# Depthwise convolution accumulators for five channel blocks moved into a dedicated PSUM bank, with the PSUM banks divided again among the tags

A Trainium2 kernel in Tile, reviewed for correctness before it was run.

## The reference

~~~python
import jax, jax.numpy as jnp
from jax import lax
import numpy as np
D_MODEL = 1024
BATCH = 1
SEQ = 512
DEPTH = 1
N_Q_HEADS = 16
N_KV_HEADS = 2
HEAD_DIM = 64
Q_PER_KV = N_Q_HEADS // N_KV_HEADS
WINDOW = 128
BLOCK = 128
ROPE_THETA = 500000.0
ROPE_DIM = HEAD_DIM // 4
ATTN_W = N_Q_HEADS * HEAD_DIM
KV_W = N_KV_HEADS * HEAD_DIM
CONV_CH = D_MODEL
CONV_WIDTH = 31
D_FF = 2816
PLE_DIM = 256
EPS = 1e-6
NEG_INF = -1e30
SPLIT_SIZES = (ATTN_W, KV_W, KV_W, 2 * CONV_CH, 2 * D_MODEL)
D_IN = sum(SPLIT_SIZES)
kernel_name = "hybrid_swa_sink_conformer_conv_macaron_ple"
def rmsnorm(x, g):
    xf = x.astype(jnp.float32)
    y = xf * lax.rsqrt(jnp.mean(xf * xf, axis=-1, keepdims=True) + EPS) * g.astype(jnp.float32)
    return y.astype(x.dtype)
def layernorm(x, g, b):
    xf = x.astype(jnp.float32)
    mu = jnp.mean(xf, axis=-1, keepdims=True)
    xc = xf - mu
    var = jnp.mean(xc * xc, axis=-1, keepdims=True)
    y = xc * lax.rsqrt(var + EPS) * g.astype(jnp.float32) + b.astype(jnp.float32)
    return y.astype(x.dtype)
def swiglu(h, w_gu, w_down):
    g, u = jnp.split(h @ w_gu, 2, axis=-1)
    return (jax.nn.silu(g) * u) @ w_down
def partial_rope(t, cos, sin):
    half = ROPE_DIM // 2
    t1 = t[..., :half]
    t2 = t[..., half:ROPE_DIM]
    rot = jnp.concatenate([t1 * cos - t2 * sin, t2 * cos + t1 * sin], axis=-1)
    return jnp.concatenate([rot.astype(t.dtype), t[..., ROPE_DIM:]], axis=-1)
def rope_tables(seq):
    inv_freq = ROPE_THETA ** (-jnp.arange(0, ROPE_DIM, 2, dtype=jnp.float32) / ROPE_DIM)
    ang = jnp.arange(seq, dtype=jnp.float32)[:, None] * inv_freq[None, :]
    return jnp.cos(ang)[None, :, None, :], jnp.sin(ang)[None, :, None, :]
def sliding_window_attention(q, k, v, sinks):
    B, S = q.shape[0], q.shape[1]
    nb = S // BLOCK
    qb = q.reshape(B, nb, BLOCK, N_KV_HEADS, Q_PER_KV, HEAD_DIM)
    def band(t):
        tb = t.reshape(B, nb, BLOCK, N_KV_HEADS, HEAD_DIM)
        prev = jnp.concatenate([jnp.zeros_like(tb[:, :1]), tb[:, :-1]], axis=1)
        return jnp.concatenate([prev, tb], axis=2)
    kb, vb = band(k), band(v)
    scale = HEAD_DIM ** -0.5
    s = jnp.einsum('bnqhgd,bnkhd->bnhgqk', qb, kb,
                   preferred_element_type=jnp.float32) * scale
    qi = jnp.arange(BLOCK)[:, None]
    kj = jnp.arange(2 * BLOCK)[None, :]
    delta = qi + BLOCK - kj
    kpos = jnp.arange(nb)[:, None, None] * BLOCK + kj[None] - BLOCK
    valid = (delta >= 0) & (delta < WINDOW) & (kpos >= 0)
    s = jnp.where(valid[None, :, None, None], s, NEG_INF)
    sink = sinks.astype(jnp.float32).reshape(N_KV_HEADS, Q_PER_KV)[None, None, :, :, None, None]
    m = jnp.maximum(jnp.max(s, axis=-1, keepdims=True), sink)
    pr = jnp.exp(s - m)
    denom = jnp.sum(pr, axis=-1, keepdims=True) + jnp.exp(sink - m)
    o = jnp.einsum('bnhgqk,bnkhd->bnqhgd', pr / denom, vb.astype(jnp.float32))
    return o.reshape(B, S, ATTN_W).astype(q.dtype)
def causal_depthwise_conv(u, w_dw, b_dw):
    up = jnp.pad(u, ((0, 0), (CONV_WIDTH - 1, 0), (0, 0)))
    y = lax.conv_general_dilated(up, w_dw[:, None, :], window_strides=(1,), padding='VALID',
                                 dimension_numbers=('NWC', 'WIO', 'NWC'),
                                 feature_group_count=CONV_CH)
    return y + b_dw
def setup_inputs(seed: int = 0) -> dict:
    key = jax.random.key(seed)
    ks = jax.random.split(key, 32)
    def nrm(k, shape, scale):
        return jax.random.normal(k, shape, jnp.float32) * scale
    def gain(k, shape):
        return 1.0 + 0.05 * jax.random.normal(k, shape, jnp.float32)
    L = DEPTH
    return {
        "x": nrm(ks[0], (BATCH, SEQ, D_MODEL), 1.0),
        "p": nrm(ks[1], (DEPTH, BATCH, SEQ, PLE_DIM), 1.0),
        "ffn1_norm": gain(ks[2], (L, D_MODEL)),
        "ffn1_wgu": nrm(ks[3], (L, D_MODEL, 2 * D_FF), D_MODEL ** -0.5),
        "ffn1_wdown": nrm(ks[4], (L, D_FF, D_MODEL), D_FF ** -0.5),
        "mix_norm": gain(ks[5], (L, D_MODEL)),
        "w_in": nrm(ks[6], (L, D_MODEL, D_IN), D_MODEL ** -0.5),
        "q_norm": gain(ks[7], (L, HEAD_DIM)),
        "k_norm": gain(ks[8], (L, HEAD_DIM)),
        "sinks": nrm(ks[9], (L, N_Q_HEADS), 0.5),
        "attn_proj": nrm(ks[10], (L, ATTN_W, D_MODEL), ATTN_W ** -0.5),
        "dw_w": nrm(ks[11], (L, CONV_WIDTH, CONV_CH), CONV_WIDTH ** -0.5),
        "dw_b": nrm(ks[12], (L, CONV_CH), 0.02),
        "conv_ln_g": gain(ks[13], (L, CONV_CH)),
        "conv_ln_b": nrm(ks[14], (L, CONV_CH), 0.02),
        "conv_proj": nrm(ks[15], (L, CONV_CH, D_MODEL), CONV_CH ** -0.5),
        "w_out": nrm(ks[16], (L, D_MODEL, D_MODEL), D_MODEL ** -0.5),
        "ffn2_norm": gain(ks[17], (L, D_MODEL)),
        "ffn2_wgu": nrm(ks[18], (L, D_MODEL, 2 * D_FF), D_MODEL ** -0.5),
        "ffn2_wdown": nrm(ks[19], (L, D_FF, D_MODEL), D_FF ** -0.5),
        "ple_proj": nrm(ks[20], (L, PLE_DIM, D_MODEL), PLE_DIM ** -0.5),
        "ple_norm": gain(ks[21], (L, D_MODEL)),
        "ple_gate_norm": gain(ks[22], (L, D_MODEL)),
        "ple_gate_w": nrm(ks[23], (L, D_MODEL, D_MODEL), D_MODEL ** -0.5),
    }
def reference(x, p, ffn1_norm, ffn1_wgu, ffn1_wdown, mix_norm, w_in, q_norm, k_norm, sinks,
              attn_proj, dw_w, dw_b, conv_ln_g, conv_ln_b, conv_proj, w_out,
              ffn2_norm, ffn2_wgu, ffn2_wdown, ple_proj, ple_norm, ple_gate_norm, ple_gate_w):
    B, S = x.shape[0], x.shape[1]
    cos, sin = rope_tables(S)
    offs = np.cumsum((0,) + SPLIT_SIZES)
    for i in range(DEPTH):
        x = x + 0.5 * swiglu(rmsnorm(x, ffn1_norm[i]), ffn1_wgu[i], ffn1_wdown[i])
        h = rmsnorm(x, mix_norm[i])
        z = h @ w_in[i]
        zq, zk, zv, zc, zg = [z[..., offs[j]:offs[j + 1]] for j in range(len(SPLIT_SIZES))]
        q = rmsnorm(zq.reshape(B, S, N_Q_HEADS, HEAD_DIM), q_norm[i])
        k = rmsnorm(zk.reshape(B, S, N_KV_HEADS, HEAD_DIM), k_norm[i])
        v = zv.reshape(B, S, N_KV_HEADS, HEAD_DIM)
        q = partial_rope(q, cos, sin)
        k = partial_rope(k, cos, sin)
        a = sliding_window_attention(q, k, v, sinks[i]) @ attn_proj[i]
        ca, cb = jnp.split(zc, 2, axis=-1)
        u = ca * jax.nn.sigmoid(cb)
        u = causal_depthwise_conv(u, dw_w[i], dw_b[i])
        c = jax.nn.silu(layernorm(u, conv_ln_g[i], conv_ln_b[i])) @ conv_proj[i]
        ga, gb = jnp.split(zg, 2, axis=-1)
        merged = jax.nn.sigmoid(ga) * a + jax.nn.sigmoid(gb) * c
        x = x + merged @ w_out[i]
        x = x + 0.5 * swiglu(rmsnorm(x, ffn2_norm[i]), ffn2_wgu[i], ffn2_wdown[i])
        e = rmsnorm(p[i] @ ple_proj[i], ple_norm[i])
        gate = jax.nn.sigmoid(rmsnorm(x, ple_gate_norm[i]) @ ple_gate_w[i])
        x = x + gate * e
    return x
_drawn_inputs = setup_inputs
def setup_inputs(seed=0):
    import zlib
    import numpy as np
    out = dict(_drawn_inputs(seed))
    spreads = {}
    factors = {'ffn1_norm': 2.785,
     'mix_norm': 2.999,
     'q_norm': 8.0,
     'k_norm': 8.0,
     'sinks': 59.437,
     'dw_b': 4.876,
     'conv_ln_g': 3.26,
     'conv_ln_b': 8.0,
     'ffn2_norm': 3.318,
     'ple_gate_norm': 53.808,
     'ple_norm': 8.0}
    for name, (base, spread) in spreads.items():
        noise = np.random.default_rng([zlib.crc32(name.encode()), seed]).standard_normal(out[name].shape)
        drawn = base * np.exp(spread * noise) if base else spread * noise
        out[name] = __import__('jax').numpy.asarray(drawn.astype(out[name].dtype))
    for name, factor in factors.items():
        out[name] = (out[name] * factor).astype(out[name].dtype)
    return out
~~~

## The kernel before

This version passed the check below.

~~~python
from contextlib import ExitStack
import concourse.bass as bass
import concourse.tile as tile
from concourse import mybir
from concourse._compat import with_exitstack
from concourse.masks import make_identity
F32 = mybir.dt.float32
F32R = mybir.dt.float32r
I32 = mybir.dt.int32
AF = mybir.ActivationFunctionType
ALU = mybir.AluOpType
AX = mybir.AxisListType
P = 128
S = 512
NT = S // P
D = 1024
KD = D // P
FF = 2816
KF = FF // P
NH = 16
NKV = 2
HD = 64
NPAIR = NH // 2
W = 128
TAPS = 31
PAD = TAPS - 1
PLE = 256
KP = PLE // P
EPS = 1e-6
PIECE = 1024
ORDER = """
a0 K0 b0 a1 b1 Q0 A0 a2 a3 b2 A1 E0 V0 b3 A2 E1 Q1 V1 a4 A3 b4 E2 E3 a5 A4 E4
b5 V2 A5 V3 a6 E5 a7 b6 A6 V4 b7 g0 g1 A7 g2 g3 V5 h0 E6 g4 V6 g5 g6 E7 h1 V7
g7 p0 h2 p1 p2 L0 p3 p4 p5 p6 p7 h3 h4 h5 h6 h7
"""
@with_exitstack
def hybrid_layer(ctx: ExitStack, tc: tile.TileContext, a: dict, out: bass.AP):
    nc = tc.nc
    const = ctx.enter_context(tc.tile_pool(name="const", bufs=1))
    wraw = ctx.enter_context(tc.tile_pool(name="wraw", bufs=3))
    wspl = ctx.enter_context(tc.tile_pool(name="wspl", bufs=3))
    act = ctx.enter_context(tc.tile_pool(name="act", bufs=1))
    tmp = ctx.enter_context(tc.tile_pool(name="tmp", bufs=6))
    small = ctx.enter_context(tc.tile_pool(name="small", bufs=4))
    psum = ctx.enter_context(tc.tile_pool(name="psum", bufs=4, space=bass.MemoryType.PSUM))
    def ps_tile(name):
        return psum.tile([P, S], F32, tag="ps", name=name, bufs=8 - NPF)
    def pf_tile(name):
        return psum.tile([P, S], F32, tag="pf", name=name, bufs=NPF)
    def ftile(name):
        return act.tile([P, S], F32, tag="a", name=name, bufs=NBIG)
    def rtile(name):
        return act.tile([P, S], F32R, tag="a", name=name, bufs=NBIG)
    NBIG = 60
    NPF = 4
    def ttile(name):
        return tmp.tile([P, S], F32, tag="t", name=name)
    ident = const.tile([P, P], F32, name="ident")
    make_identity(nc, ident)
    ones = const.tile([P, P], F32, name="ones")
    nc.vector.memset(ones, 1.0)
    def cload(key, shape):
        t = const.tile(shape, F32, name=f"c_{key}")
        nc.sync.dma_start(t, a[key])
        return t
    def split_into(hi, lo, src, scale=None, eng=nc.vector):
        if scale is None:
            nc.scalar.activation(hi, src, AF.Copy)
            eng.tensor_tensor(lo, src, hi.bitcast(F32), op=ALU.subtract)
        else:
            nc.scalar.activation(hi, src, AF.Copy, scale=scale)
            nc.vector.scalar_tensor_tensor(
                lo, src, scale, hi.bitcast(F32), op0=ALU.mult, op1=ALU.subtract
            )
    def split(name, src, scale=None):
        hi, lo = rtile(f"{name}_h"), rtile(f"{name}_l")
        split_into(hi, lo, src, scale)
        return hi, lo
    def piece(src, eng=nc.vector):
        n = src.shape[1]
        raw = wraw.tile([P, PIECE], F32, tag="raw", name="raw")
        hi = wspl.tile([P, PIECE], F32R, tag="hi", name="whi")
        lo = wspl.tile([P, PIECE], F32R, tag="lo", name="wlo")
        nc.sync.dma_start(raw[:, 0:n], src)
        split_into(hi[:, 0:n], lo[:, 0:n], raw[:, 0:n], eng=eng)
        return hi, lo
    def mm3(ps, w, x, start, stop):
        nc.tensor.matmul(ps, w[1], x[0], start=start, stop=False)
        nc.tensor.matmul(ps, w[0], x[0], start=False, stop=False)
        nc.tensor.matmul(ps, w[0], x[1], start=False, stop=stop)
    def part(w, s):
        return w[0][:, s], w[1][:, s]
    def rsqrt(name, v, n):
        y = small.tile([P, n], F32, tag=f"y{n}", name=f"{name}_y", bufs=2 if n > 8 else 4)
        h = small.tile([P, n], F32, tag=f"h{n}", name=f"{name}_h", bufs=2)
        nc.vector.tensor_single_scalar(
            h.bitcast(I32), v.bitcast(I32), 1, op=ALU.logical_shift_right
        )
        nc.vector.tensor_scalar(
            y.bitcast(I32), h.bitcast(I32), -1, 0x5F3759DF, op0=ALU.mult, op1=ALU.add
        )
        nc.vector.tensor_scalar(h, v, -0.5, None, op0=ALU.mult)
        for _ in range(3):
            b = small.tile([P, n], F32, tag=f"b{n}", name=f"{name}_b", bufs=2)
            nc.vector.tensor_tensor(b, y, y, op=ALU.mult)
            nc.vector.tensor_tensor(b, b, h, op=ALU.mult)
            nc.vector.scalar_tensor_tensor(y, b, 1.5, y, op0=ALU.add, op1=ALU.mult)
        return y
    def colsum(name, acc):
        ps = ps_tile(f"{name}_cs")
        for t in range(NT):
            nc.tensor.matmul(
                ps[:, t : t + 1], acc[:, t * P : (t + 1) * P], ones[:, 0:1], start=True, stop=True
            )
        return ps[:, 0:NT]
    def mean_rstd(name, acc, n):
        ps = colsum(name, acc)
        v = small.tile([P, NT], F32, tag="v", name=f"{name}_v")
        nc.vector.tensor_scalar(v, ps, 1.0 / n, EPS, op0=ALU.mult, op1=ALU.add)
        return rsqrt(name, v, NT)
    def spread(name, r):
        dg = tmp.tile([P, NT, P], F32, tag="t", name=f"{name}_dg")
        nc.vector.tensor_tensor(
            dg,
            ident.unsqueeze(1).broadcast_to([P, NT, P]),
            r.unsqueeze(2).broadcast_to([P, NT, P]),
            op=ALU.mult,
        )
        ps = ps_tile(f"{name}_sp")
        nc.tensor.matmul(ps, ones, dg.rearrange("p t q -> p (t q)"), start=True, stop=True)
        rb = tmp.tile([P, S], F32, tag="rb", name=f"{name}_rb", bufs=3)
        nc.scalar.copy(rb, ps)
        return rb
    class SumSq:
        def __init__(self, name):
            self.name = name
            self.acc = tmp.tile([P, S], F32, tag="acc", name=f"{name}_acc", bufs=2)
            self.n = 0
        def add(self, v, on_act=False):
            to = self.acc if self.n == 0 else ttile(f"{self.name}_sq{self.n}")
            if on_act:
                nc.scalar.activation(to, v, AF.Square)
            else:
                nc.gpsimd.tensor_tensor(to, v, v, op=ALU.mult)
            if self.n:
                nc.gpsimd.tensor_tensor(self.acc, self.acc, to, op=ALU.add)
            self.n += 1
    g_all = const.tile([P, 8, KD], F32, name="g_all")
    nc.scalar.dma_start(g_all, a["gains"])
    g_ffn1, g_mix, g_ffn2, g_gate, g_ple, dwb, lng, lnb = (g_all[:, i] for i in range(8))
    xt = const.tile([P, KD, S], F32, name="xt")
    x = [xt[:, k] for k in range(KD)]
    h = []
    ss = SumSq("n1")
    first = None
    for k in range(KD):
        nc.sync.dma_start(x[k], a["xT"][k])
        if k % 4 == 0:
            first_raw = wraw.tile([P, PIECE], F32, tag="raw", name=f"rawf{k}")
            first_hi = wspl.tile([P, PIECE], F32R, tag="hi", name=f"whif{k}")
            first_lo = wspl.tile([P, PIECE], F32R, tag="lo", name=f"wlof{k}")
            first = (first or []) + [(first_hi, first_lo)]
        s = slice((k % 4) * 256, (k % 4) * 256 + 256)
        nc.sync.dma_start(first_raw[:, s], a["wgu1"][k // 4][:, s])
        split_into(first_hi[:, s], first_lo[:, s], first_raw[:, s])
        h.append(split(f"h1_{k}", x[k], g_ffn1[:, k : k + 1]))
        ss.add(x[k], on_act=True)
    masks = qcs = kcs = gqk = sinks = dww = None
    def consts():
        nonlocal masks, qcs, kcs, gqk, sinks, dww
        masks = cload("masks", [P, 2, 2 * W])
        cs = ttile("cs")[:, 0 : NT * 32].rearrange("p (t i d) -> p t i d", t=NT, i=2)
        nc.sync.dma_start(cs, a["cs"])
        gq = cload("gq", [P, HD])
        gk = cload("gk", [P, HD])
        sinks = cload("sinks", [P, NH])
        dww = cload("dww", [P, KD, TAPS])
        def table(name, g):
            tab = const.tile([P, NT, 2, 16], F32, name=name)
            for i, src, dst in ((0, 0, 0), (0, 8, 8), (1, 8, 0), (1, 0, 8)):
                nc.gpsimd.tensor_tensor(
                    tab[:, :, i, dst : dst + 8],
                    cs[:, :, i, dst : dst + 8],
                    g[:, src : src + 8].unsqueeze(1).broadcast_to([P, NT, 8]),
                    op=ALU.mult,
                )
            return tab
        qcs, kcs = table("qcs", gq), table("kcs", gk)
        gqk = const.tile([P, HD - 16], F32, name="gqk")
        nc.gpsimd.tensor_tensor(gqk, gq[:, 16:HD], gk[:, 16:HD], op=ALU.mult)
    def ffn(tag, wgu, wdown, h, ss, first, after):
        rb = None
        acts = []
        for i in range(KF):
            if i == 0 and first is not None:
                ws = first
            else:
                ws = [piece(wgu[2 * i + kh]) for kh in range(2)]
            pg, pu = pf_tile(f"{tag}_g{i}"), ps_tile(f"{tag}_u{i}")
            for k in range(KD):
                w = ws[k // 4]
                c = (k % 4) * 256
                for j, ps in enumerate((pg, pu)):
                    mm3(ps, part(w, slice(c + j * P, c + (j + 1) * P)), h[k], k == 0, k == KD - 1)
            if rb is None:
                r = mean_rstd(f"{tag}_n", ss.acc, D)
                rb = spread(f"{tag}_n", r)
            if i == 1 and first is not None:
                consts()
            g = ttile(f"{tag}_gs{i}")
            nc.vector.tensor_tensor(g, pg, rb, op=ALU.mult)
            nc.scalar.activation(g, g, AF.Silu)
            u = ttile(f"{tag}_us{i}")
            nc.vector.tensor_tensor(u, pu, rb, op=ALU.mult)
            nc.vector.tensor_tensor(u, u, g, op=ALU.mult)
            acts.append(split(f"{tag}_a{i}", u))
        for o in range(KD):
            ps = pf_tile(f"{tag}_d{o}")
            for k0 in range(0, KF, 8):
                kn = min(8, KF - k0)
                w = piece(wdown[o][:, k0 * P : (k0 + kn) * P])
                for k in range(k0, k0 + kn):
                    mm3(ps, part(w, slice((k - k0) * P, (k - k0 + 1) * P)), acts[k], k == 0, k == KF - 1)
            nc.vector.scalar_tensor_tensor(x[o], ps, 0.5, x[o], op0=ALU.mult, op1=ALU.add)
            after(o)
    def next_norm(tag, gain):
        h, ss = [], SumSq(f"{tag}_ss")
        def after(o):
            h.append(split(f"{tag}_h{o}", x[o], gain[:, o : o + 1]))
            ss.add(x[o])
        return h, ss, after
    h2, ss2, after = next_norm("mix", g_mix)
    ffn("f1", a["wgu1"], a["wd1"], h, ss, first, after)
    def proj(tag, w_piece, h, nk=KD, off=0, bank=None):
        ps = (bank or pf_tile)(tag)
        for k in range(nk):
            c = off + k * P
            mm3(ps, part(w_piece, slice(c, c + P)), h[k], k == 0, k == nk - 1)
        return ps
    us, ys, pas = [None] * KD, [None] * KD, [None] * KD
    def conv_in(c):
        pas[c] = proj(f"ca{c}", piece(a["wzc"][2 * c]), h2)
    def conv_gate(c):
        pb = proj(f"cb{c}", piece(a["wzc"][2 * c + 1]), h2)
        sg = ttile(f"sg{c}")
        nc.vector.tensor_tensor(sg, pb, rb2, op=ALU.mult)
        nc.scalar.activation(sg, sg, AF.Sigmoid)
        nc.gpsimd.tensor_tensor(sg, sg, rb2, op=ALU.mult)
        us[c] = ftile(f"u{c}")
        nc.vector.tensor_tensor(us[c], pas[c], sg, op=ALU.mult)
        with tc.high_priority(offset=-800):
            conv(c)
    def conv(c):
        u = us[c]
        ys[c] = y = ftile(f"y{c}")
        nc.vector.tensor_scalar(
            y, u, dww[:, c, PAD:TAPS], dwb[:, c : c + 1], op0=ALU.mult, op1=ALU.add
        )
        for d in range(1, TAPS):
            wk = dww[:, c, PAD - d : TAPS - d]
            yd, ud = y[:, d:S], u[:, 0 : S - d]
            if c in (0, 2, 4):
                t = tmp.tile([P, S], F32, tag="ct", name=f"ct{c}_{d}", bufs=2)[:, 0 : S - d]
                nc.scalar.activation(t, ud, AF.Copy, scale=wk)
                nc.gpsimd.tensor_tensor(yd, yd, t, op=ALU.add)
            else:
                nc.vector.scalar_tensor_tensor(yd, ud, wk, yd, op0=ALU.mult, op1=ALU.add)
    def heads_rsqrt(tag, zs, n, scale):
        v = small.tile([P, NT * n], F32, tag=f"hv{n}", name=f"{tag}_v", bufs=2)
        for t, z3 in enumerate(zs):
            sq = tmp.tile([P, n, HD], F32, tag="t", name=f"{tag}_sq{t}")
            nc.gpsimd.tensor_tensor(sq, z3, z3, op=ALU.mult)
            nc.vector.reduce_sum(v[:, t * n : (t + 1) * n], sq, axis=AX.X)
        c = 1.0 / scale**2
        nc.vector.tensor_scalar(v, v, c / HD, c * EPS, op0=ALU.mult, op1=ALU.add)
        r = rsqrt(tag, v, NT * n)
        return [r[:, t * n : (t + 1) * n] for t in range(NT)]
    def rope(tag, z3, n, tab, t):
        w = tmp.tile([P, n, 16], F32, tag="rope", name=f"{tag}_w", bufs=2)
        cos = tab[:, t, 0].unsqueeze(1).broadcast_to([P, n, 16])
        for d in (0, 8):
            sin = tab[:, t, 1, d : d + 8].unsqueeze(1).broadcast_to([P, n, 8])
            nc.gpsimd.tensor_tensor(w[:, :, d : d + 8], z3[:, :, 8 - d : 16 - d], sin, op=ALU.mult)
        nc.gpsimd.tensor_tensor(z3[:, :, 0:16], z3[:, :, 0:16], cos, op=ALU.mult)
        nc.gpsimd.tensor_tensor(z3[:, :, 0:16], z3[:, :, 0:16], w, op=ALU.add)
    def token_major(tag, pieces, kper, n):
        per = S // n
        banks = [pf_tile(f"{tag}b{b}") for b in range(NT // per)]
        pss = [banks[t % len(banks)][:, (t // len(banks)) * n :][:, 0:n] for t in range(NT)]
        ws = {}
        for t0 in range(0, NT, len(banks)):
            for i, src in enumerate(pieces):
                w = ws[i] = ws[i] if i in ws else piece(src)
                for kk in range(kper):
                    k = i * kper + kk
                    wk = part(w, slice(kk * n, (kk + 1) * n))
                    for t in range(t0, t0 + len(banks)):
                        xk = part(h2[k], slice(t * P, (t + 1) * P))
                        mm3(pss[t], xk, wk, k == 0, k == KD - 1)
        return pss
    kT = [rtile(f"kT{i}") for i in range(2)]
    vp = [act.tile([P, 2, 3, HD], F32R, tag="a", name=f"v{t}", bufs=NBIG) for t in range(NT)]
    def keys_values():
        pss = token_major("kv", [a["wkv"][i] for i in range(2)], 4, 2 * P)
        norm2()
        k3s = []
        for t in range(NT):
            z = ftile(f"zkv{t}")[:, 0 : 2 * P]
            nc.scalar.activation(z, pss[t], AF.Copy, scale=r2k[:, t : t + 1])
            nc.vector.memset(vp[t].bitcast(F32)[:, :, 1], 0.0)
            z4 = z.rearrange("p (b d) -> p b d", d=HD)
            split_into(vp[t][:, 0, 0::2], vp[t][:, 1, 0::2], z4[:, 2:4])
            k3s.append(z4[:, 0:2])
        rk = heads_rsqrt("k", k3s, NKV, 1.0)
        for t, k3 in enumerate(k3s):
            nc.vector.tensor_tensor(k3, k3, rk[t].unsqueeze(2).broadcast_to([P, NKV, HD]), op=ALU.mult)
            rest = k3[:, :, 16:HD]
            nc.gpsimd.tensor_tensor(rest, rest, gqk.unsqueeze(1).broadcast_to([P, NKV, HD - 16]), op=ALU.mult)
            rope(f"k{t}", k3, NKV, kcs, t)
            pt = ps_tile(f"kTp{t}")
            nc.tensor.transpose(pt[:, 0:P], k3.rearrange("p h d -> p (h d)"), ident)
            s = slice(t * P, (t + 1) * P)
            split_into(kT[0][:, s], kT[1][:, s], pt[:, 0:P])
    zq, rq = {}, {}
    def queries(g):
        pss = token_major(f"q{g}_", [a["wq"][4 * g + i] for i in range(4)], 2, S)
        for t in range(NT):
            z = zq[g, t] = ftile(f"zq{g}_{t}")
            nc.scalar.activation(z, pss[t], AF.Copy, scale=r2k[:, t : t + 1])
        z3s = [zq[g, t].rearrange("p (h d) -> p h d", d=HD) for t in range(NT)]
        rq[g] = heads_rsqrt(f"q{g}", z3s, 8, HD**-0.5)
        for t in range(NT):
            rope(f"q{g}_{t}", z3s[t], 8, qcs, t)
    oF = [ftile(f"oF{j}") for j in range(NPAIR)]
    state = {}
    def scores(g, t):
        pt = ps_tile(f"qTp{g}_{t}")
        for j in range(4):
            nc.tensor.transpose(pt[:, j * P : (j + 1) * P], zq[g, t][:, j * P : (j + 1) * P], ident)
        qT = split(f"qT{g}_{t}", pt)
        nk = W if t == 0 else 2 * W
        k0 = max(0, t - 1) * P
        s = [
            act.tile([P, 2, 2 * W], F32, tag="a", name=f"s{g}_{t}_{i}", bufs=NBIG) for i in range(4)
        ]
        m = small.tile([P, 8], F32, tag="m", name=f"m{g}_{t}")
        sk = small.tile([P, 8], F32, tag="sk", name=f"sk{g}_{t}")
        nc.gpsimd.tensor_copy(
            sk.rearrange("p (h j) -> p h j", h=2),
            sinks.rearrange("p (h j) -> p h j", h=2)[:, :, 4 * g : 4 * g + 4],
        )
        mask = masks[:, min(t, 1), 0:nk]
        for hh in range(2):
            rows = slice(hh * HD, (hh + 1) * HD)
            for jj in range(2):
                ps = ps_tile(f"sc{g}_{t}_{hh}_{jj}").rearrange("p (j k) -> p j k", j=2)
                i0 = hh * 2 + jj
                for jl in range(2):
                    j = 2 * jj + jl
                    q = [qT[i][rows, j * P : (j + 1) * P] for i in range(2)]
                    kk = [kT[i][rows, k0 : k0 + nk] for i in range(2)]
                    mm3(ps[:, jl, 0:nk], q, kk, True, True)
                    i = 2 * i0 + jl
                    nc.vector.tensor_tensor_reduce(
                        s[i0][:, jl, 0:nk], ps[:, jl, 0:nk], mask, rq[g][t][:, 2 * j + hh : 2 * j + hh + 1],
                        sk[:, i : i + 1], ALU.add, ALU.max, m[:, i : i + 1],
                    )
        state[g, t] = s, m, sk, nk
    def softmax(g, t):
        s, m, sk, nk = state[g, t]
        es = small.tile([P, 8], F32, tag="es", name=f"es{g}_{t}")
        nc.vector.tensor_tensor(es, sk, m, op=ALU.subtract)
        nc.scalar.activation(es, es, AF.Exp)
        nm = small.tile([P, 8], F32, tag="nm", name=f"nm{g}_{t}")
        nc.vector.tensor_scalar(nm, m, -1.0, None, op0=ALU.mult)
        den = small.tile([P, 8], F32, tag="den", name=f"den{g}_{t}")
        for i in range(8):
            si = s[i // 2][:, i % 2, 0:nk]
            nc.scalar.activation(si, si, AF.Exp, bias=nm[:, i : i + 1], accum_out=den[:, i : i + 1])
        nc.vector.tensor_tensor(den, den, es, op=ALU.add)
        nc.vector.reciprocal(den, den)
        for i in range(8):
            si = s[i // 2][:, i % 2, 0:nk]
            if i in (6, 7):
                nc.scalar.activation(si, si, AF.Copy, scale=den[:, i : i + 1])
            else:
                nc.gpsimd.tensor_scalar(si, si, den[:, i : i + 1], 1.0, op0=ALU.mult, op1=ALU.mult)
    def values(g, t):
        s, _, _, nk = state[g, t]
        k0 = max(0, t - 1) * P
        parts = []
        for hh in range(2):
            for c in range(nk // W):
                pt = ps_tile(f"pT{g}_{t}_{hh}_{c}")
                for j in range(4):
                    nc.tensor.transpose(
                        pt[:, j * P : (j + 1) * P],
                        s[hh * 2 + j // 2][:, j % 2, c * W : (c + 1) * W],
                        ident,
                    )
                parts.append((hh, c, split(f"p{g}_{t}_{hh}_{c}", pt)))
        po = ps_tile(f"o{g}_{t}")
        for n, (hh, c, pr) in enumerate(parts):
            v = vp[k0 // P + c]
            vv = [v[:, i, hh : hh + 2].rearrange("p a d -> p (a d)") for i in range(2)]
            mm3(po, vv, pr, n == 0, n == len(parts) - 1)
        for j in range(4):
            nc.scalar.copy(oF[4 * g + j][:, t * P : (t + 1) * P], po[:, j * P : (j + 1) * P])
    sga = [None] * KD
    def attn_gate(o):
        pg = proj(f"ga{o}", piece(a["wzg"][2 * o], eng=nc.gpsimd), h2)
        sg = sga[o] = ftile(f"sga{o}")
        nc.vector.tensor_tensor(sg, pg, rb2, op=ALU.mult)
        nc.scalar.activation(sg, sg, AF.Sigmoid)
    r2k = const.tile([P, NT], F32, name="r2k")
    rb2 = None
    def norm2():
        nonlocal rb2
        r2 = mean_rstd("mix_n", ss2.acc, D)
        nc.vector.tensor_copy(r2k, r2)
        rb2 = spread("mix_n", r2)
    oT, mas = [], [None] * KD
    def attn_proj(o):
        if o == 0:
            oT.extend(split(f"oT{j}", oF[j]) for j in range(NPAIR))
        pa = proj(f"ap{o}", piece(a["wap"][o]), oT)
        nc.vector.tensor_tensor(sga[o], pa, sga[o], op=ALU.mult)
        mas[o] = sga[o]
    sgb = [None] * KD
    def conv_out_gate(o):
        pg = proj(f"gb{o}", piece(a["wzg"][2 * o + 1], eng=nc.gpsimd), h2)
        sg = sgb[o] = ftile(f"sgb{o}")
        nc.vector.tensor_tensor(sg, pg, rb2, op=ALU.mult)
        nc.scalar.activation(sg, sg, AF.Sigmoid)
    cv = []
    def conv_norm():
        acc = tmp.tile([P, S], F32, tag="acc", name="ln_acc", bufs=2)
        for c in range(KD):
            if c == 1:
                nc.gpsimd.tensor_tensor(acc, ys[0], ys[1], op=ALU.add)
            elif c > 1:
                nc.gpsimd.tensor_tensor(acc, acc, ys[c], op=ALU.add)
        mu = small.tile([P, NT], F32, tag="mu", name="ln_mu")
        nc.vector.tensor_scalar(mu, colsum("ln_m", acc), 1.0 / D, None, op0=ALU.mult)
        mub = spread("ln_m", mu)
        ssl = SumSq("ln_v")
        for c in range(KD):
            nc.vector.tensor_tensor(ys[c], ys[c], mub, op=ALU.subtract)
            ssl.add(ys[c], on_act=True)
        rbl = spread("ln_v", mean_rstd("ln_v", ssl.acc, D))
        for c in range(KD):
            nc.vector.tensor_tensor(ys[c], ys[c], rbl, op=ALU.mult)
            nc.scalar.activation(
                ys[c], ys[c], AF.Silu, bias=lnb[:, c : c + 1], scale=lng[:, c : c + 1]
            )
            cv.append(split(f"cv{c}", ys[c]))
    steps = {
        "K": lambda n: keys_values(),
        "Q": queries,
        "a": conv_in,
        "b": conv_gate,
        "g": attn_gate,
        "p": attn_proj,
        "h": conv_out_gate,
        "L": lambda n: conv_norm(),
        "A": lambda n: scores(n // NT, n % NT),
        "E": lambda n: softmax(n // NT, n % NT),
        "V": lambda n: values(n // NT, n % NT),
    }
    for step in ORDER.split():
        steps[step[0]](int(step[1:]))
    mg = []
    for o in range(KD):
        pc = proj(f"cp{o}", piece(a["wcp"][o]), cv)
        nc.vector.tensor_tensor(sgb[o], pc, sgb[o], op=ALU.mult)
        nc.vector.tensor_tensor(mas[o], mas[o], sgb[o], op=ALU.add)
        mg.append(split(f"mg{o}", mas[o]))
    h3, ss3, after = next_norm("f2", g_ffn2)
    for o in range(KD):
        ps = proj(f"wo{o}", piece(a["wout"][o]), mg)
        nc.vector.tensor_tensor(x[o], ps, x[o], op=ALU.add)
        after(o)
    h4, ss4, after4 = next_norm("pg", g_gate)
    pin = []
    def after(o):
        after4(o)
        if o == KD - 3:
            for k in range(KP):
                t = ttile(f"pin{k}")
                nc.sync.dma_start(t, a["pT"][k])
                pin.append(split(f"pin{k}", t))
    ffn("f2", a["wgu2"], a["wd2"], h3, ss3, None, after)
    rb4 = None
    es = []
    sse = SumSq("ple")
    for i in range(2):
        w = piece(a["wple"][i])
        for j in range(4):
            ps = proj(f"e{4 * i + j}", w, pin, KP, j * KP * P, bank=(pf_tile, ps_tile)[j % 2])
            if i + j == 0:
                rb4 = spread("pg", mean_rstd("pg", ss4.acc, D))
            e = ftile(f"e{4 * i + j}")
            nc.scalar.copy(e, ps)
            es.append(e)
            sse.add(ps, on_act=True)
    rbe = spread("ple", mean_rstd("ple", sse.acc, D))
    for o in range(KD):
        nc.vector.scalar_tensor_tensor(
            es[o], es[o], g_ple[:, o : o + 1], rbe, op0=ALU.mult, op1=ALU.mult
        )
    for o in range(KD):
        ps = proj(f"pg{o}", piece(a["wgate"][o]), h4)
        gt = ttile(f"gt{o}")
        n = S // 2 if o == KD - 1 else S
        for c in range(0, S, n):
            v = slice(c, c + n)
            nc.vector.tensor_tensor(gt[:, v], ps[:, v], rb4[:, v], op=ALU.mult)
            nc.scalar.activation(gt[:, v], gt[:, v], AF.Sigmoid)
            nc.vector.tensor_tensor(gt[:, v], gt[:, v], es[o][:, v], op=ALU.mult)
            nc.vector.tensor_tensor(x[o][:, v], x[o][:, v], gt[:, v], op=ALU.add)
            nc.sync.dma_start(out[o][:, v], x[o][:, v])
def _layout(inputs):
    import numpy as np
    f = {k: np.asarray(v) for k, v in inputs.items()}
    def feat(v):
        return v.reshape(KD, P).T
    def kxn(w):
        kt, nt = w.shape[0] // P, w.shape[1] // P
        return w.reshape(kt, P, nt, P).transpose(2, 1, 0, 3).reshape(nt, P, kt * P)
    def wgu(w):
        v = w.reshape(2, 4, P, 2, KF, P)
        return v.transpose(4, 0, 2, 1, 3, 5).reshape(2 * KF, P, PIECE)
    order = [h for j in range(NPAIR) for h in (j, j + NPAIR)]
    win = f["w_in"][0]
    o = np.cumsum([0, NH * HD, NKV * HD, NKV * HD, 2 * D, 2 * D])
    wq = win[:, : o[1]].reshape(D, NH, HD)[:, order].reshape(4, 2, P, 2, S)
    wq = wq.transpose(3, 0, 2, 1, 4).reshape(8, P, PIECE)
    wkv = win[:, o[1] : o[3]].reshape(2, 4, P, 2 * P).transpose(0, 2, 1, 3).reshape(2, P, PIECE)
    def pairs(w):
        t = kxn(w)
        n = t.shape[0] // 2
        return t.reshape(2, n, *t.shape[1:]).transpose(1, 0, 2, 3).reshape(t.shape)
    wap = f["attn_proj"][0].reshape(NH, HD, D)[order].reshape(NH * HD, D)
    half = HD // 8
    inv = np.float32(500000.0) ** (-np.arange(0, 16, 2, dtype=np.float32) / np.float32(16))
    ang = np.arange(S, dtype=np.float32)[:, None] * inv[None, :].astype(np.float32)
    cos, sin = np.cos(ang), np.sin(ang)
    cs = np.stack([np.concatenate([cos, cos], 1), np.concatenate([-sin, sin], 1)], 1)
    cs = cs.astype(np.float32).reshape(NT, P, 2, 2 * half).transpose(1, 0, 2, 3)
    qi, kj = np.arange(W)[:, None], np.arange(2 * W)[None, :]
    delta = qi + W - kj
    band = np.where((delta >= 0) & (delta < W), 0.0, -1e30)
    head = np.where(qi - kj >= 0, 0.0, -1e30)
    masks = np.stack([head, band], 1).astype(np.float32)
    rows = lambda v: np.broadcast_to(v, (P, v.shape[-1]))
    gains = np.stack(
        [
            feat(f[k][0])
            for k in (
                "ffn1_norm", "mix_norm", "ffn2_norm", "ple_gate_norm",
                "ple_norm", "dw_b", "conv_ln_g", "conv_ln_b",
            )
        ],
        1,
    )
    arrays = {
        "xT": f["x"][0].T.reshape(KD, P, S),
        "pT": f["p"][0, 0].T.reshape(KP, P, S),
        "gains": gains,
        "wgu1": wgu(f["ffn1_wgu"][0]),
        "wd1": kxn(f["ffn1_wdown"][0]),
        "wgu2": wgu(f["ffn2_wgu"][0]),
        "wd2": kxn(f["ffn2_wdown"][0]),
        "wq": wq,
        "wkv": wkv,
        "wzc": pairs(win[:, o[3] : o[4]]),
        "wzg": pairs(win[:, o[4] : o[5]]),
        "gq": rows(f["q_norm"][0]),
        "gk": rows(f["k_norm"][0]),
        "sinks": rows(f["sinks"][0]),
        "wap": kxn(wap),
        "dww": f["dw_w"][0].T.reshape(KD, P, TAPS).transpose(1, 0, 2),
        "wcp": kxn(f["conv_proj"][0]),
        "wout": kxn(f["w_out"][0]),
        "wple": kxn(f["ple_proj"][0]).reshape(2, 4, P, KP * P).transpose(0, 2, 1, 3).reshape(2, P, PIECE),
        "wgate": kxn(f["ple_gate_w"][0]),
        "cs": cs,
        "masks": masks,
    }
    return {k: np.ascontiguousarray(v) for k, v in arrays.items()}
def kernel(**inputs):
    import numpy as np
    import concourse.bacc as bacc
    from concourse.bass_utils import run_bass_kernel_spmd as run
    arrays = _layout(inputs)
    nc = bacc.Bacc("TRN2", target_bir_lowering=False, num_devices=1)
    aps = {
        k: nc.dram_tensor(f"in_{k}", v.shape, mybir.dt.from_np(v.dtype), kind="ExternalInput").ap()
        for k, v in arrays.items()
    }
    out = nc.dram_tensor("out_T", (KD, P, S), F32, kind="ExternalOutput").ap()
    with tile.TileContext(nc, schedule_with_timeline_sim=True) as tc:
        hybrid_layer(tc, aps, out)
    r = run(nc, [{f"in_{k}": v for k, v in arrays.items()}], core_ids=[0])
    got = r.results[0]["out_T"]
    return np.ascontiguousarray(got.reshape(D, S).T).reshape(1, S, D)
~~~

## The change

Channel blocks 1, 3, 5, 6 and 7 of the causal depthwise convolution run entirely on the Vector engine as a 31-tap chain. The change keeps their running sum in a PSUM tile under a new tag `cv`, so that each tap reads only one tensor from SBUF and does not compete with GpSimd for the shared SBUF read interface. When the chain is done, the Scalar engine copies the sum to the SBUF tile `y` that the layer norm reads. The bank comes from the `ps` tag, which drops from four buffers to three; blocks 0, 2 and 4 keep their Scalar-plus-GpSimd path in SBUF.

~~~diff
--- before.py
+++ after.py
@@ -43,17 +43,20 @@
     tmp = ctx.enter_context(tc.tile_pool(name="tmp", bufs=6))
     small = ctx.enter_context(tc.tile_pool(name="small", bufs=4))
     psum = ctx.enter_context(tc.tile_pool(name="psum", bufs=4, space=bass.MemoryType.PSUM))
     def ps_tile(name):
-        return psum.tile([P, S], F32, tag="ps", name=name, bufs=8 - NPF)
+        return psum.tile([P, S], F32, tag="ps", name=name, bufs=8 - NPF - NCV)
     def pf_tile(name):
         return psum.tile([P, S], F32, tag="pf", name=name, bufs=NPF)
+    def cv_tile(name):
+        return psum.tile([P, S], F32, tag="cv", name=name, bufs=NCV)
     def ftile(name):
         return act.tile([P, S], F32, tag="a", name=name, bufs=NBIG)
     def rtile(name):
         return act.tile([P, S], F32R, tag="a", name=name, bufs=NBIG)
     NBIG = 60
     NPF = 4
+    NCV = 1
     def ttile(name):
         return tmp.tile([P, S], F32, tag="t", name=name)
     ident = const.tile([P, P], F32, name="ident")
     make_identity(nc, ident)
@@ -252,20 +255,24 @@
             conv(c)
     def conv(c):
         u = us[c]
         ys[c] = y = ftile(f"y{c}")
+        own = c in (0, 2, 4)
+        acc = y if own else cv_tile(f"yc{c}")
         nc.vector.tensor_scalar(
-            y, u, dww[:, c, PAD:TAPS], dwb[:, c : c + 1], op0=ALU.mult, op1=ALU.add
+            acc, u, dww[:, c, PAD:TAPS], dwb[:, c : c + 1], op0=ALU.mult, op1=ALU.add
         )
         for d in range(1, TAPS):
             wk = dww[:, c, PAD - d : TAPS - d]
-            yd, ud = y[:, d:S], u[:, 0 : S - d]
-            if c in (0, 2, 4):
+            yd, ud = acc[:, d:S], u[:, 0 : S - d]
+            if own:
                 t = tmp.tile([P, S], F32, tag="ct", name=f"ct{c}_{d}", bufs=2)[:, 0 : S - d]
                 nc.scalar.activation(t, ud, AF.Copy, scale=wk)
                 nc.gpsimd.tensor_tensor(yd, yd, t, op=ALU.add)
             else:
                 nc.vector.scalar_tensor_tensor(yd, ud, wk, yd, op0=ALU.mult, op1=ALU.add)
+        if not own:
+            nc.scalar.copy(y, acc)
     def heads_rsqrt(tag, zs, n, scale):
         v = small.tile([P, NT * n], F32, tag=f"hv{n}", name=f"{tag}_v", bufs=2)
         for t, z3 in enumerate(zs):
             sq = tmp.tile([P, n, HD], F32, tag="t", name=f"{tag}_sq{t}")
~~~

## The check

The check is the build for the chip, then a run in the instruction-level simulator with its race detector on. The run must end, and the outputs must be finite and agree with the reference within bounds. The ways it can end:

A. it passes
B. a data race: two accesses to the same memory (SBUF, PSUM or DRAM) that nothing orders, a PSUM bank conflict among them
C. a semaphore race: a wait that different increments can meet, or an increment or clear that is not ordered with a wait and can change what the wait sees
D. deadlock or hang: instructions wait on each other for ever, whether the build finds the cycle, the simulator stops, or the run times out
E. NaN or inf turns up in an output or on the way
F. wrong values: finite, but they differ from the reference by more than the check allows
G. a read of memory that was never written or still holds another tile's data, or an access out of bounds
H. the build refuses the kernel: no space, an operand or instruction that the hardware rules do not allow, or a check of the builder such as low-precision accumulation
I. the chip stops the program with an error

## The review, before the run

**PSUM space.** One `[P, S]` F32 tile is 512 × 4 = 2 KiB, which is one bank. The tags now hold `ps` 8 − 4 − 1 = 3, `pf` 4 and `cv` 1, eight banks in all. `NCV` is assigned before any of the tile helpers is called.

**Operand rules.** The first tap is `tensor_scalar(acc, u, ...)`, with an fp32 PSUM output, an SBUF input and two `[P, 1]` SBUF scalars. Each later tap reads `ud` from SBUF and `yd` from PSUM, and writes `yd`. The Trainium skill's PSUM page allows a Vector instruction one tensor input from PSUM and asks for 4-byte writes; both hold. All operands start at partition 0, and offsets `d` are whole fp32 elements. GpSimd never sees `acc` when it is PSUM. Its adds run only under `if own:`, where `acc = y`, and `conv_norm` reads `ys[c]`, which is always the SBUF tile.

**Initialisation and values.** The first tap writes all 512 columns, so no tap reads unwritten bytes. PSUM written-bits matter only to matmuls, and none touches the `cv` bank. `yd` is input and output at the same addresses, with no shift. Tap order, fp32 arithmetic and the bias are as before. `nc.scalar.copy(y, acc)` is an fp32 copy of the whole tile, so the numerics are unchanged.

**Ordering.** Tap-to-tap, tap-to-copy and copy-to-next-block dependencies all run through pool tiles, so Tile emits the waits. With `bufs=NCV` = 1, the first tap of block 3 waits until block 1's copy has released the bank. No other tag shares that bank, so PE, ACT and DVE cannot meet there unordered.

**Slots of `ps`, now 3.** The longest overlap is in `ffn` at `i == 0`. `pu` is held until `rb` exists, while `colsum` and then `spread` each take a `ps` tile. That makes three tiles in order, and `colsum` is already read when `spread` is written. `pu1` is the fourth and comes after the read of `pu0` in code. In `values`, each `pT` is split before the next is written, and `po` comes last. In `scores`, `qTp` and each `sc` tile are consumed at once. `keys_values`, `conv_norm` and the PLE part hold at most two or three. No `ps` tile needs one three places later before it can be released.

**Slots of `a`, 60.** This place deserves the least trust. The first write of `y` for the five blocks moves from the start of the chain to its end, at the low priority of `offset=-800`. Later `a` tiles are first written after it.

Within `conv` no other `a` tile is written between the two points, so the code order of first writes is unchanged. At these places the live tiles in code order stay within 60:

- During FFN1, 16 `h1` and 44 `acts` tiles make 60.
- At V5 there are 16 `h2`, 4 `vp`, 8 `ys`, 8 `oF`, 4 `sga`, at most 12 `s`, and up to 8 split tiles. `kT` is already free after A7, so the bound is 60.
- In `conv_norm` there are 16 `h2`, 16 `oT`, 8 `mas`, 3 `sgb` and 8 `ys`, plus the `cv` splits. The last split reaches 53 + 7 = 60.

The new edges are chain → `y`, and previous `y` copy → next chain. Both point from earlier code to later code. The chain itself needs only `us[c]`, `dww`, `dwb` and the bank. No cycle forms. The cost can be stalls, since later `a` tiles wait for a low-priority chain, but the run ends.

**Other tags.** `pf`, `t`, `rb`, `ct` and the weight tags keep their sizes and uses. The five blocks use no `t` or `ct` tile in `conv`.

Chances: A 92%, B 1%, C 0.5%, D 3%, E 0.5%, F 0.5%, G 0.5%, H 1.5%, I 0.5%.

Forecast: A.

## The result

The version passed the check. It also gave the right result on a Trainium2 chip.

## An earlier try

An earlier version of this change deadlocked:

~~~text
DeadlockException: Deadlock detected!
Tile sk1_0_4280 (needed by I-4281, InstTensorCopy from kernel.py::355) is waiting for a slot of tag 'sk' of pool 'small' (bufs=4); all of that tag's slots are held by sk0_0_3258, sk0_1_3501, sk0_2_3677, sk0_3_4020.
Tile whi_3156 (needed by I-3159, InstActivation from kernel.py::71) is waiting for a slot of tag 'hi' of pool 'wspl' (bufs=3); all of that tag's slots are held by whi_3066, whi_3096, whi_3126.
Tile raw_3358 (needed by I-3361, InstDMACopy from kernel.py::87) is waiting for a slot of tag 'raw' (without tag= or offset=, a tile's tag is its name) of pool 'wraw' (bufs=3); all of that tag's slots are held by raw_3155, raw_3296, raw_3327.
Tile q0_b3_3064 (needed by I-3080, InstMatmult from kernel.py::91) is waiting for a slot of tag 'pf' of pool 'psum' (bufs=3); all of that tag's slots are held by q0_b0_3061, q0_b1_3062, q0_b2_3063.
If the tiles on a line above must be live at the same time, raise bufs= for their tag or give some of them another tag.
  line 609, in kernel: with tile.TileContext(nc, schedule_with_timeline_sim=True) as tc:
~~~

From that version to this one:

~~~diff
--- before.py
+++ after.py
@@ -54,7 +54,7 @@
     def rtile(name):
         return act.tile([P, S], F32R, tag="a", name=name, bufs=NBIG)
     NBIG = 60
-    NPF = 3
+    NPF = 4
     NCV = 1
     def ttile(name):
         return tmp.tile([P, S], F32, tag="t", name=name)
~~~

## Why

**Which tag gives up the bank.** The earlier try decides this. The only line between it and this version is `NPF`, 3 there and 4 here. With `bufs=8 - NPF - NCV`, the split was `pf` 3, `ps` 4, `cv` 1; now it is `pf` 4, `ps` 3, `cv` 1. Both fill eight banks, so the total was never the fault.

`queries` calls `token_major` with `n = S`, so `per` is 1 and `banks = [pf_tile(f"{tag}b{b}") for b in range(NT // per)]` makes four tiles. Every weight piece is multiplied into all four banks before the next piece begins. There are four pieces and three slots in each weight tag, so the four banks must be live together.

In that try the numbers count out, taking one per tile or instruction:
- 3061 to 3064 are the four banks, and 3065 to 3067 are raw, hi and lo of the first piece.
- 3068 to 3070 load and split it, and 3071 to 3079 are nine matmuls for t = 0, 1, 2.
- I-3080 is the first matmul for t = 3. Each piece takes 30 numbers, so `whi_3156` is the fourth piece.

In code order the first writes of `q0_b0` to `q0_b2` come before I-3080, which waits for one of their slots. Those three are released only after the evacuation, which follows matmuls on the fourth piece. The fourth piece, later in code than I-3080, waits for a `hi` slot. The three earlier pieces hold all three, because each still has t = 3 matmuls to serve. Those matmuls need `q0_b3`, so the cycle closes.

The `raw` and `sk` lines fit as followers. `raw_3155` waits for its split into `whi_3156`. The `sk0_*` tiles, later in code than the Q0 projection, have readers that depend on it, and `sk1_0` is later still.

**`ps` at three.** In `ffn` at `i == 0`, `pu` stays live across `colsum` and `spread`, which is three tiles at most. `colsum` is read by `mean_rstd` before `spread` is written. In `scores` and `values` each tile is consumed before the code needs several more. This build passed with three; two was not run.

**The single `cv` bank.** Blocks 1, 3, 5, 6 and 7 take it in turn. `nc.scalar.copy(y, acc)` is the last reader, so the next block's first tap waits for that copy. Setting `ys[c]` to the PSUM tile would have kept block 1's bank until `conv_norm`, at step `L0`. Block 3 comes before that in code, so it would wait for a holder with a later reader (not run). GpSimd would also have met a PSUM operand in `conv_norm`.

**Operands.** In `nc.vector.scalar_tensor_tensor(yd, ud, wk, yd, ...)` only `yd` is in PSUM. The Trainium skill's page "PSUM — Partial Sum Buffer" says a second PSUM tensor input reads as zeros without an error. A `u` kept in PSUM would have been such a second input (not run).

**Values.** The first tap writes all 512 columns with weight and bias. Later taps read and write the same `acc[:, d:S]`, and tap order and dtype are unchanged.

**Tag `a`.** The first write of `y` moves to the end of the chain, but no other `a` tile is first written within `conv`, so the order is kept. The pass agrees with the review's counts of at most 60 at the places it lists.

**Not settled.** No timing is shown, so nothing tells whether the chain runs faster or whether contention falls. How much slack `ps` and `a` have is also open.

## On a chip

The check counts a PSUM bank conflict among the data races; the Trainium skill's PSUM page describes such a collision on silicon as an error with wrong data. Here the result itself states that this version gave the right answer on a Trainium2 chip, which agrees with the pass; speed on the chip is not shown.

## The review in hindsight

The forecast of A was right. The deciding steps were the count of overlapping `ps` tiles against three slots, and the finding that the new waits "point from earlier code to later code".

One count lay outside what this forecast needed. The review closed `pf` with "keep their sizes and uses", which is true and was enough here, since `pf` kept the four slots with which the version before passed; it did not count what `pf` needs. `queries` holds four `pf` tiles at once, so four is an exact minimum, and the earlier try deadlocked when the bank was taken there. `NT // per` with `n = S`, and four pieces against three weight slots, show this without a run. Counting it would have shown that `pf` could not give up the bank and why `ps` was the tag to shrink.

The review put its least trust in the `a` slots. Nothing shown contradicts its counts at the places it lists, but the place where this change is known to break is the division of the PSUM banks.

## What to carry to other kernels

When a new PSUM tag takes a bank from another, count for each old tag the most tiles that must be live together, not only the sum of eight banks. A loop that multiplies each weight piece into every accumulator keeps, in code order, all those accumulators live until the last piece. With one accumulator slot too few and more pieces than weight slots, the two tags can wait on each other, as they did in the earlier try. For a tag with a single slot, check that the last reader comes before the next tile's first write in code.
